# A change to a kernel

A Trainium2 kernel in raw Bass. Each change is traced through the code before it is run; then its result is given, and at the end why.

## The inputs

From the reference program:

~~~python
D_MODEL = 1024
BATCH = 1
SEQ = 512
DEPTH = 1
CTX_LEN = 256
GRID_W = 64
N_MIXERS = 2
EPS = 1e-6
N_MOD = 6
HG_EXPAND = 128
HG_HEADS = D_MODEL // HG_EXPAND
HG_DV = D_MODEL // HG_HEADS
HG_CHUNK = 64
N_HG_PROJ = 5
POOL_WINDOWS = (2, 4, 8, 16)
POOL_GROUPS = len(POOL_WINDOWS)
POOL_GDIM = D_MODEL // POOL_GROUPS
N_EXPERTS = 16
N_EXPERT_GROUPS = 4
EXPERTS_PER_GROUP = N_EXPERTS // N_EXPERT_GROUPS
TOP_K = 2
D_EXPERT = 256
DEPTH_2 = 2
CHUNK = 64
N_CONV_LAYERS = (DEPTH_2 + 1) // 2
N_GDN_LAYERS = DEPTH_2 // 2
CONV_WIDTH = 3
GDN_HEADS = 8
GDN_HEAD_DIM = D_MODEL // GDN_HEADS
GDN_QK_DIM = GDN_HEADS * GDN_HEAD_DIM
GDN_V_DIM = GDN_HEADS * GDN_HEAD_DIM
GDN_CONV_WIDTH = 4
GDN_IN_DIM = 2 * GDN_QK_DIM + 2 * GDN_V_DIM + 2 * GDN_HEADS
N_GROUPS = 8
EXPERTS_PER_GROUP_2 = 8
N_EXPERTS_2 = N_GROUPS * EXPERTS_PER_GROUP_2
D_EXPERT_2 = D_MODEL // 4
D_SHARED = D_MODEL // 2
MOE_BLOCK = 128
NORM_EPS = 1e-6
_drawn_inputs = setup_inputs
def setup_inputs(seed=0):
    out = dict(first_inputs(seed))
    for name, value in second_inputs(seed + 1).items():
        if name != "x":
            out[name + "_2"] = value
    return out
def setup_inputs(seed=0):
    import zlib
    import numpy as np
    out = dict(_drawn_inputs(seed))
    spreads = {}
    factors = {'ctx': 27.267,
     'c_ctx': 6.793,
     'hg_lb_bwd': 2.975,
     'gdn_norm_w_2': 14.11,
     'moe_group_b_2': 5.052,
     'moe_expert_b_2': 5.57,
     'hg_lb_fwd': 4.157}
    for name, (base, spread) in spreads.items():
        noise = np.random.default_rng([zlib.crc32(name.encode()), seed]).standard_normal(out[name].shape)
        drawn = base * np.exp(spread * noise) if base else spread * noise
        out[name] = __import__('jax').numpy.asarray(drawn.astype(out[name].dtype))
    for name, factor in factors.items():
        out[name] = (out[name] * factor).astype(out[name].dtype)
    return out
~~~

## The kernel

This version passes the check below. Parts that the changes do not touch are left out, as marked.

~~~python
F = 1024
# ... lines 2 to 8 stand in the diff
    f32 = mybir.dt.float32
    i32 = mybir.dt.int32
# ... lines 11 to 16 stand in the diff
        return ctx.enter_context(nc.sbuf_tensor(name, shape, dt))
    def sem(name):
        return ctx.enter_context(nc.semaphore(name))
    class Queue:
        def __init__(self, name, chained):
            self.sem, self.n, self.ops, self.chained, self.first = sem(name), 0, [], chained, []
            self.outer = []
        def put(self, fn, waits=(), mark=True):
            waits = list(waits) + self.first
            self.first = []
# ... lines 27 to 33 stand in the diff
                self.n += 1
                self.ops[-1][2] = (self.sem, 1)
            return (self.sem, self.n)
        def begin(self):
            self.last()
            self.outer.append((self.ops, self.n))
            self.ops = []
        def end(self, over):
            self.last()
            outer, before = self.outer.pop()
            made = [(self.sem, before, self.n - before)] if self.n > before else []
            def dmas(ops):
                for i in ops:
                    if i[0] is None:
                        yield from dmas(i[2])
                    elif i[2] and i[3] is not None:
                        yield (i[2][0], i[3], 16)
            made += dmas(self.ops)
            outer.append([None, over, self.ops, made])
            self.ops = outer
    PEQ, VEQ, ACQ, GPQ = Queue("s_pe", False), Queue("s_ve", True), Queue("s_ac", True), Queue("s_gp", True)
    SPQ = Queue("s_sp", False)
    QS = (SPQ, PEQ, VEQ, GPQ, ACQ)
    class Dma:
        def __init__(self, name, queue, n, once=False):
            self.q, self.sems, self.n, self.once = queue, [sem(f"{name}{i}") for i in range(n)], 0, once
        def put(self, fn, waits=()):
            s = self.sems[self.n % len(self.sems)]
            turn = self.n // len(self.sems)
            self.n += 1
            waits = list(waits) + ([(s, 16 * turn)] if turn else [])
            if self.q.chained and self.q.n:
# ... lines 66 to 72 stand in the diff
            return [(s, 16 * ((self.n - i + k - 1) // k)) for i, s in enumerate(self.sems) if self.n > i]
    RINGN = 8
    RD = Dma("d_ring", SPQ, RINGN)
    LD = Dma("d_ld", SPQ, 12)
    AD = Dma("d_act", ACQ, 8)
    GD = Dma("d_gp", GPQ, 8)
    def V(fn, *w):
        return VEQ.put(fn, w)
    def A(fn, *w):
        return ACQ.put(fn, w)
    def G(fn, *w):
        return GPQ.put(fn, w)
    def mm(o, l, r, st, sp, *w):
        PEQ.put(lambda e: e.matmul(o, l, r, start=st, stop=sp), w, mark=None)
    def tr(o, i, *w):
        PEQ.put(lambda e: e.transpose(o, i, ident[:, :]), w, mark=None)
    def act(o, i, f, *w, **kw):
        return A(lambda e: e.activation(o, i, f, **kw), *w)
    def tables():
        ACQ.put(lambda e: e.preload_act_table_set("natural_log_exp_and_others"), mark=False)
    def tt(Q, o, a, b, op, *w):
        return Q(lambda e: e.tensor_tensor(o, a, b, op), *w)
    def ts(Q, o, a, s1, s2, op0, op1, *w):
        if s2 is None:
# ... lines 97 to 104 left out
    def barrier():
        marks = [q.last() for q in (PEQ, VEQ, ACQ, GPQ)] + LD.marks() + AD.marks() + GD.marks()
        for q in (PEQ, VEQ, ACQ, GPQ):
            q.first = q.first + [m for m in marks if m[1]]
        return marks
# ... lines 110 to 116 stand in the diff
    ring = sb("ring", [128, RINGN * 2048])
    ar = sb("arena", [128, 32256])
# ... lines 119 to 129 left out
    cols = sb("cols", [128, 512])
    sc = sb("sc", [128, 24])
    mod1 = sb("mod1", [128, 96])
# ... lines 133 to 137 left out
    PS = ctx.enter_context(nc.psum_tensor("PS", [128, 8, 512], f32))
    def view(off, *shape):
        n = 1
        for s in shape:
            n *= s
        v = ar[:, off:off + n]
        if len(shape) == 1:
            return v
        names = "abcd"[:len(shape)]
        return v.rearrange(f"p ({' '.join(names)}) -> p {' '.join(names)}", **dict(zip(names, shape)))
    def part(off):
        return second[AR0 + off][:, :].rearrange("p (k n) -> p k n", k=8)
    def mm3(o, l, r, st, sp, *w):
        mm(o, l[0], r[0], st, False, *w)
        mm(o, l[1], r[0], False, False)
        mm(o, l[0], r[1], False, sp)
    def bc(a, *shape):
        return a.to_broadcast([a.shape[0], *shape])
    class Bank:
        def __init__(self, i):
            self.i, self.ap, self.free = i, PS[:, i, :], (VEQ.sem, 0)
# ... lines 159 to 167 left out
    class Unit:
        done = None
    class Ring:
        def __init__(self, slots, held):
            self.slots, self.n, self.held = slots, 0, held
        def load(self, src, k, reg=None):
# ... lines 174 to 179 left out
            waits = [lambda: before.done] if before else []
            dst = u.ap
            u.ready = RD.put(lambda e: e.dma_start(dst, src(e) if callable(src) else src), waits)
            return u
        def cols(self, w, c0):
            return self.load(w[:, c0:c0 + 256].rearrange("(k p) n -> p k n", p=128), 8)
    R = Ring(list(range(RINGN)), {})
    wread, wn = [[], []], [0]
    def two_parts_begin():
        R.slots, R.n = [0, 1, 2, 3], 0
        was = [lambda u=R.held[s]: u.done for s in (4, 5, 6, 7) if s in R.held]
        wread[:] = [was, was]
    def two_parts(un):
        i = wn[0] % 2
        wn[0] += 1
        hi, lo = (second[4 * 2048][:, (2 * i + j) * 2048:(2 * i + j + 1) * 2048].rearrange("p (k n) -> p k n", k=8) for j in range(2))
        jh = act(hi, un.ap, ACT.Copy, un.ready, *wread[i])
        un.done = tt(V, lo, un.ap, hi.bitcast(f32), ALU.subtract, jh, un.ready)
        return i, (hi, lo), (jh, un.done)
    def two_parts_end():
        for s_ in (4, 5, 6, 7):
            R.held[s_] = Unit()
            R.held[s_].done = PEQ.last()
        R.slots, R.n = [4, 5, 6, 7, 0, 1, 2, 3], 0
# ... lines 204 to 253 left out
    jl = LD.put(lambda e: e.dma_start(xl, I["x"][0].rearrange("(t p) d -> p t d", p=128)))
    BM, N1, N2, LF, LB, CC = 0, 48, 56, 64, 80, 96
    stage_in(0, BM, rows(I["b_mod"][0]))
    stage_in(0, N1, rows(I["norm1_g"][0]))
    stage_in(0, N2, rows(I["norm2_g"][0]))
    stage_in(0, LF, I["hg_lb_fwd"].rearrange("a (r p) -> (a r) p", p=128))
    stage_in(0, LB, I["hg_lb_bwd"].rearrange("a (r p) -> (a r) p", p=128))
    stage_in(0, CC, rows(I["c"][0]))
    stage_in(0, CC + 8, rows(I["c_ctx"]))
    stage_in(0, CC + 16, rows(I["c_2"][0]))
    stage_in(1, 0, I["ada_b_2"].rearrange("a (r p) -> (a r) p", p=128))
    stage_in(1, 96, I["conv_w_2"][0].rearrange("a (r p) -> (a r) p", p=128))
    stage_in(2, 0, I["gdn_conv_w_2"][0].rearrange("a (r p) -> (a r) p", p=128))
    stage_in(3, 0, I["norm_w_2"].rearrange("a b (r p) -> (a b r) p", p=128))
    stage_in(3, 64, rows(I["final_g"]))
# ... lines 269 to 271 left out
    b0.free = act(cols[:, :], b0.ap, ACT.Copy, PEQ.last())
    colA, colB, colC, colD = (cols[:, j * 128:(j + 1) * 128] for j in range(4))
    silu_c = act(sc[:, :], colA[:, CC:CC + 24], ACT.Silu)
    tables()
# ... lines 276 to 281 stand in the diff
    mread = [(PEQ.sem, 0)] * 2
    def mod_unit(w, u, which, nv, bias, dest, turn, ring_):
        un = ring_.cols(w, 256 * u)
        b = turn.get()
        for r_ in range(2):
            for j in range(4):
                mm(b.ap[32 * j:32 * j + 32, 0:256], crep[which][:, 4 * r_ + j, :], un.ap[:, 4 * r_ + j, :],
                   r_ == 0, r_ == 1, un.ready, crep_done, b.free)
        un.done = PEQ.last()
        i = mcount[0] % 2
        mcount[0] += 1
        b.free = j = act(mrows[i], b.ap[:, 0:256], ACT.Copy, un.done, mread[i])
        mod_flush()
        mpend.append(lambda: mod_turn(i, j, u, nv, bias, dest, turn))
    def mod_flush():
        while mpend:
            mlast[0] = mpend.pop()()
        return mlast[0]
    def mod_turn(i, j, u, nv, bias, dest, turn):
        b = turn.get()
# ... lines 302 to 304 left out
        t3 = mtmp[:, 0:2 * nv].rearrange("p (f v) -> p f v", v=nv)
        b.free = red(t3, b.ap[:, 0:256].rearrange("p (f j v) -> p f v j", j=4, v=32)[:, :, 0:nv, :], ALU.add, pk)
# ... lines 307 to 312 stand in the diff
        return rsqrt(dst[:, 0:len(tiles)], n, ACQ.last())
    def rsqrt(s, n, *w):
# ... lines 315 to 317 left out
    r = rstd_of(rs, [xc[:, t, :] for t in range(2)] + [xl[:, t, :] for t in range(4)], F, view(19456, F), jc, jl)
# ... lines 319 to 321 left out
    for u in range(8):
        mod_unit(I["w_mod"][0], u, 0, 2, colA[:, BM:BM + 48], m1, allb, R)
    mod_flush()
    ABS1 = small[:, 0:48]
    def ab(dst, g, mod, ch):
        stt(dst[:, 0:8], mod[:, 8 * ch + 8:8 * ch + 16], 1.0, g, ALU.add, ALU.mult)
        return cp(V, dst[:, 8:16], mod[:, 8 * ch:8 * ch + 8])
    ROWV = {}
    at = 0
    for name, src in (("gnorm", I["hg_gnorm"][0]), ("gdn_norm", I["gdn_norm_w_2"][0]), ("rb", I["router_b"]),
                      ("gb0", I["moe_group_b_2"][0]), ("eb0", I["moe_expert_b_2"][0]),
                      ("gb1", I["moe_group_b_2"][1]), ("eb1", I["moe_expert_b_2"][1]),
                      ("alog", I["gdn_a_log_2"][0]), ("dt", I["gdn_dt_bias_2"][0])):
        n = src.shape[0]
        ROWV[name] = vec[:, at:at + n]
        LD.put(lambda e, o=ROWV[name], s=src: e.dma_start(o, s.partition_broadcast(128)))
        at += n
    ab(ABS1[:, 0:16], colA[:, N1:N1 + 8], m1[:, :, 1], 0)
    ab1 = ab(ABS1[:, 16:32], colA[:, N1:N1 + 8], m1[:, :, 0], 0)
    hT = view(0, 8, 768)
    for k in range(8):
# ... lines 343 to 345 left out
        for t in range(4):
            tr(b2.ap[:, t * 128:(t + 1) * 128], xl[:, t, k * 128:(k + 1) * 128], b2.free)
# ... lines 348 to 353 stand in the diff
    j = VEQ.last()
    act(lt, nd, ACT.Abs, j)
# ... lines 356 to 358 left out
    tt(V, la, la, lt, ALU.add, j)
    tt(V, lbm, la, nd, ALU.subtract)
# ... lines 361 to 381 stand in the diff
    for ne, c_, nov, p in ((16, 128, 7, 128), (64, 40, 26, 104)):
        y_ds[ne] = o = nc.dram_tensor(f"y_d{ne}", ((ne + nov) * c_, F), f32, kind="Internal").ap()
        zd.append(GD.put(lambda e, o=o[ne * c_:, :], p=p: e.dma_start(
            o.rearrange("(t p) d -> p t d", p=p), bc(zrow[0:p].unsqueeze(1), o.shape[0] // p, F)), [zr]))
    P0 = 20480
    qt_, kt_, kd, qcz = [], [], [], []
    for o in (P0, 12288):
        qt_.append(view(o, 512))
        kt_.append(view(o + 512, 512))
        kd.append(view(o + 1024, 768))
        qcz.append(view(o + 1792, 8, 128))
    kdz = view(P0 + 2816, 12, 128)
    scT = [view(P0 + 4352, 4, 128), view(P0 + 4864, 4, 128)]
    Sall = view(P0 + 5376, 8, 128)
    Stm = view(P0 + 6400, 2, 128)
# ... lines 397 to 403 stand in the diff
    pb = Banks(banks[3:8])
    hgu = {}
    M_ = {}
    def step(g):
        next(g, None)
    def proj(it):
        h, d = it // 2, it % 2
        if it % 4 == 0:
            hgu["q"] = R.cols(w_in, 128 * h)
            hgu[0] = R.cols(w_in, 2 * F + 128 * h)
            hgu[1] = R.cols(w_in, 3 * F + 128 * h)
        off = 128 * (h % 2)
        un = hgu[d]
        for k in range(8):
            mm(banks[1].ap, un.ap[:, k, off:off + 128], hT[:, k, 256:768], k == 0, k == 7, un.ready, banks[1].free)
        yield
        for k in range(8):
            mm(banks[2].ap[:, 0:256], un.ap[:, k, off:off + 128], hT[:, k, 0:256], k == 0, k == 7, banks[2].free)
        un.done = PEQ.last()
        M_["z", it] = un.done
        yield
        if d == 0:
            un = hgu["q"]
# ... lines 427 to 431 left out
    def elem(it):
# ... lines 433 to 462 left out
        x4 = tt(G, ch(T[4]), bc(end, 12, 64), c5, ALU.subtract, cum)
# ... lines 464 to 477 left out
    def body(it):
# ... lines 479 to 487 left out
        pk = PEQ.last()
# ... lines 489 to 497 left out
        ba.free = k1 = cp(V, kz[64:128, 0:4, 1, :], a4[64:128])
        act(kz[0:64, 4:6, 0, :], b4[0:64], ACT.Copy, pk)
        bb.free = k2 = act(kz[64:128, 4:6, 1, :], b4[64:128], ACT.Copy)
        m, o, src = (mfi, mbi)[d], scT[d], bs.ap.rearrange("p (t c) -> p t c", c=128)
        bs.free = sco = V(lambda e, o=o, m=m, src=src: e.copy_predicated(o, bc(m[:, :].unsqueeze(1), 4, 128), src), ps_)
# ... lines 503 to 505 left out
        for s0 in (0, 4, 8):
            b = pb.get()
            part = order[s0:s0 + 4]
# ... lines 509 to 511 left out
            for x_, n in enumerate(part):
                s_ = s0 + x_
                kv = b.ap[:, x_ * 128:(x_ + 1) * 128]
                if s_ < 3:
                    dst = Stm[:, s_ % 2, :]
                else:
                    dst = Sall[:, s_ - 3 if d == 0 else 10 - s_, :]
                if s_ == 0:
                    st = cp(V, dst, kv, pk, pe)
                else:
                    st = stt(dst, prev, dec[i][:, n:n + 1], kv, ALU.mult, ALU.add, pk, M_["dec", it], pe)
                prev = dst
            b.free = st
        M_["st", it] = st
        yield
        b = pb.get()
        for p in range(4):
            o = b.ap[:, p * 128:(p + 1) * 128]
            mm(o, scT[d][:, p, :], v[:, 2 + p, hc], True, False, sco, b.free)
            for n in (2 * p, 2 * p + 1):
                mm(o, qcz[i][:, n, :], Sall[:, n, :], False, n % 2 == 1, st, *made)
        M_["pe", it] = pk = PEQ.last()
        yield
        b3 = b.ap.rearrange("p (t c) -> p t c", c=128)
        if d == 0:
            M_["o"] = b.free = act(og[:, :, hc], b3, ACT.Copy, pk, *zd)
        else:
            b.free = j = tt(V, og[:, :, hc], og[:, :, hc], b3, ALU.add, pk, M_["o"])
            for t in range(4):
                M_["o"] = act(view(16256, 128), og[:, t, hc], ACT.Square, j, accum_out=hs[:, t, h:h + 1])
# ... lines 542 to 553 stand in the diff
            pass
        if it == 0:
            for _ in elem(0):
                pass
    for it in range(16):
# ... lines 559 to 564 stand in the diff
        step(E)
# ... lines 566 to 572 stand in the diff
        step(B)
        step(P)
        ada_units(1)
        ada_units(1)
        step(B)
# ... lines 578 to 586 stand in the diff
                tr(b.ap[:, t * 128:(t + 1) * 128], src[:, t, k * 128:(k + 1) * 128], b.free, *w)
            j = PEQ.last()
            o = b.ap
            if ab is not None:
                o = full[:, k, :]
                if k % 2:
# ... lines 593 to 603 stand in the diff
        for k in range(8):
            b = turn.get()
# ... lines 606 to 608 left out
            o = dst[:, k, :]
            if ab is None:
                b.free = act(o, b.ap, ACT.Copy, pk) if k % 2 else cp(V, o, b.ap, pk)
            elif k % 2:
                b.free = act(o, b.ap, ACT.Identity, pk, jab, scale=ab[:, k:k + 1], bias=ab[:, 8 + k:9 + k])
            else:
                b.free = ts(V, o, b.ap, ab[:, k:k + 1], ab[:, 8 + k:9 + k], ALU.mult, ALU.add, pk)
            last.append(b.free)
# ... lines 617 to 621 left out
    def row_of(col, dst, diag, *w):
        d3 = diag.rearrange("p (k j) -> p k j", j=128)
        j = tt(G, d3, bc(ident[:, :].unsqueeze(1), 8, 128), bc(col.unsqueeze(2), 8, 128), ALU.mult, ACQ.last(), VEQ.last(), *w)
        for n in range(2):
            b = allb.get()
            mm(b.ap, ones[:, :], diag[:, n * 512:(n + 1) * 512], True, True, j, b.free)
# ... lines 628 to 635 stand in the diff
                nxt = two_parts(R.cols(w, 256 * u + 256))
            for p in range(2):
                b = allb.get()
                for t in (2 * p, 2 * p + 1):
                    c = slice(t * 128, (t + 1) * 128)
                    for k in range(8):
                        mm3(b.ap[:, (t % 2) * 256:(t % 2) * 256 + 256], (a[0][:, k, c], a[1][:, k, c]),
                            (wp[0][:, k, :], wp[1][:, k, :]), k == 0, k == 7, b.free, *jw, *marks[k])
                pk = PEQ.last()
                if p:
                    wread[i] = [pk]
                b.free = evac(u, p, b.ap.rearrange("p (t n) -> p t n", t=2), pk)
    abn = [[nrm[:, 32 * i + 16 * s:32 * i + 16 * s + 16] for s in range(2)] for i in range(2)]
    gts = [[small[:, 192 + 16 * i + 8 * s:200 + 16 * i + 8 * s] for s in range(2)] for i in range(2)]
    for i in range(2):
        for s in range(2):
            ab(abn[i][s], colD[:, 32 * i + 16 * s:32 * i + 16 * s + 8], m2[i], 3 * s)
            tt(V, gts[i][s], m2[i][:, 24 * s + 16:24 * s + 24], colD[:, 32 * i + 16 * s + 8:32 * i + 16 * s + 16], ALU.mult)
# ... lines 654 to 660 stand in the diff
        tt(V, o3, o3, bc(hs[:, t, :].unsqueeze(2), 8, 128), ALU.mult, j)
        tt(V, o3, o3, bc(ROWV["gnorm"].unsqueeze(1), 8, 128), ALU.mult)
    mo, jg = [], []
    def turn_gated(u):
        for k in (2 * u, 2 * u + 1):
            b = allb.get()
            for t in range(4):
                tr(b.ap[:, t * 128:(t + 1) * 128], og[:, t, k * 128:(k + 1) * 128], b.free, *jg[u])
            pk = PEQ.last()
            jh = act(oT[0][:, k, :], b.ap, ACT.Copy, pk)
# ... lines 671 to 696 stand in the diff
        cnt[0] += 1
        fr = tt(V, o, b, bc(grow[:, 256 * u:256 * u + 256].unsqueeze(1), 2, 256), ALU.mult, pk, gr)
# ... lines 699 to 707 stand in the diff
    XG = [view(16384 + 1024 * i, F) for i in range(3)]
    XGT = [view(19456 + 1024 * i, 8, 128) for i in range(2)]
# ... lines 710 to 712 left out
    YB = [view(23040 + 1024 * i, F) for i in range(2)]
    GROW, DIAG = view(25088, F), view(26112, F)
    SHA = view(27136, 4, 512)
    WR = view(29184, 8, 73)
    RTX = view(29768, 2048)
    RTY = view(31816, 64)
    def router_weights(layer, *w):
        NR = 16 if layer < 0 else 73
        o = wrt[:, 0:8 * NR].rearrange("p (k n) -> p k n", n=NR)
        if layer < 0:
            parts = ((o, I["router_w"]),)
        else:
            parts = ((o[:, :, 0:8], I["moe_group_w_2"][layer]), (o[:, :, 8:72], I["moe_expert_w_2"][layer]),
                     (o[:, :, 72:73], I["shared_gate_w_2"][layer]))
        return o, [LD.put(lambda e, o=o, s=s: e.dma_start(o, s.rearrange("(k p) n -> p k n", p=128),
                                                          allow_slow_non_contiguous=True), w) for o, s in parts]
    def moe(layer, NE, ab, wg, wu, wd, shared, gate_col, xn, after, router):
        G_ = 1 if layer < 0 else 2
        W, C, NTH, NOV = ((128, 128, 3, 7), (64, 40, 12, 26))[G_ - 1]
        NS, NV = NE // G_, NOV // G_
# ... lines 733 to 738 stand in the diff
            n = 1
            for s in shape:
# ... lines 741 to 743 left out
            assert rt[0] <= 14336
            return o if dt is None else o.bitcast(dt)
        wr, jw = router
        barrier()
        zx = [G(lambda e, o=o: e.memset(o, 0.0)) for o in XG][-1]
        xd = AD.put(lambda e: e.dma_start(xn_d.rearrange("(t p) d -> p t d", p=128), XN), [xn])
        bL = banks[7]
        def logits(k, j):
            mm(bL.ap[0:NR, :], wr[:, k, :], H2T[:, k, :], k == 0, k == 7, bL.free, j, *jw)
        transposed(XN, H2T, xn, ab=ab, turn=Banks(banks[0:6]), then=logits)
        LT = DIAG[0:NR, 0:512]
        pk_router = PEQ.last()
        bL.free = j = act(LT, bL.ap[0:NR, :], ACT.Copy, pk_router)
# ... lines 757 to 760 left out
        pk = PEQ.last()
        gr = row_of(gate_col, GROW, RTX[:, 0:1024], pk)
        if layer < 0:
            gr = row_of(colD[:, 64:72], view(27136, F), RTX[:, 1024:2048])
# ... lines 765 to 837 left out
        pk = PEQ.last()
# ... lines 839 to 853 left out
        b.free = VEQ.last()
# ... lines 855 to 884 left out
        pk = PEQ.last()
# ... lines 886 to 888 left out
        b.free = VEQ.last()
        ts(V, tz, tk, 0.0, 5000.0, ALU.is_equal, ALU.mult)
        idx_done = stt(idx, tk, -1.0, tz, ALU.add, ALU.add)
        def shared_steps():
# ... lines 893 to 898 left out
            for p in range(2):
                ug, uu = pair
                for f in range(2):
                    o = SHA[:, 2 * p + f, :]
                    for un in pair:
# ... lines 904 to 907 left out
                        if un is ug:
# ... lines 909 to 913 left out
                if p == 0:
                    pair = [RS.cols(sgw, 256), RS.cols(suw, 256)]
# ... lines 916 to 918 left out
            for t in range(4):
                for n in range(2):
                    b = allb.get()
                    for k in range(4):
                        un = dn[k // 2]
                        mm(b.ap, SHA[:, k, t * 128:(t + 1) * 128], un.ap[:, k % 2, n * 512:(n + 1) * 512],
                           k == 0, k == 3, un.ready, b.free, sh)
                    pk = PEQ.last()
# ... lines 927 to 932 stand in the diff
        def gather(n):
            i = n % 3
            gath[n] = (GD if n < NS else OD).put(lambda e: e.indirect_dma_start(
# ... lines 936 to 938 left out
        def turn(n):
# ... lines 940 to 946 left out
            for k in range(4):
                ba.free = ts(V, XGT[i][:, k, :], ba.ap[:, k * 128:(k + 1) * 128], ab[:, k:k + 1], ab[:, 8 + k:9 + k],
# ... lines 949 to 1031 left out
        S = shared_steps() if shared is not None else iter(())
        next(S, None)
        for n in range(NS):
# ... lines 1035 to 1039 left out
            if n + 1 < NS:
                turn(n + 1)
# ... lines 1042 to 1047 left out
            if n == 4 and layer < 1:
                ahead.append(router_weights(layer + 1, pk_router))
        hidden(NS - 1)
        for _ in S:
# ... lines 1052 to 1057 stand in the diff
        for q in QS:
            q.put(fetch, [ei_done], mark=False)
        for q in QS:
            q.begin()
        for j in range(NV):
# ... lines 1063 to 1066 left out
            turn(NS + j)
# ... lines 1068 to 1070 left out
            for q in QS:
                q.end(lambda e, j=j: count[e] > G_ * j)
        for q in QS:
# ... lines 1074 to 1079 stand in the diff
            bounds_check=NY - 1, oob_is_err=False), done) for i in range(8)]
        SPQ.first = SPQ.first + [gm[7]]
        a0s = [act(XN[:, t, :], ybuf[2 * t], ACT.Copy, gm[2 * t], scale=w12[:, t, 0:1])
               for t in range(4 if shared is None else 0)]
        def mix(t):
            if shared is None:
# ... lines 1086 to 1088 left out
            j = stt(XN[:, t, :], ybuf[2 * t + 1], w12[:, t, 1:2], XN[:, t, :], ALU.mult, ALU.add, gm[2 * t + 1], *([a0] if shared is None else []))
            if layer < 0:
                tt(V, XN[:, t, :], XN[:, t, :], GROW, ALU.mult, gr)
                j = tt(V, x[:, t, :], x[:, t, :], XN[:, t, :], ALU.add)
                return square(t, x[:, t, :], 0, j)
# ... lines 1094 to 1100 stand in the diff
        return rsqrt(ss, F)
    def post(grow, gr, *w):
        def f(t, r):
            stt(XN[:, t, :], XN[:, t, :], rs[:, t:t + 1], grow, ALU.mult, ALU.mult, r, gr)
            return tt(V, x[:, t, :], x[:, t, :], XN[:, t, :], ALU.add, *w)
        return f
    def norm_x(t, r):
        return act(XN[:, t, :], x[:, t, :], ACT.Copy, r, scale=rs[:, 4 + t:5 + t])
    def tiles(first, second, after):
        m, j = {}, None
        for i in range(4 + 2):
            if i < 4:
                m[i] = first(i)
            if 0 <= i - 1 < 4:
                j = second(i - 1, m[i - 1])
                if after:
                    m[i - 1] = after(i - 1, j)
            if after and 0 <= i - 2 < 4:
                j = norm_x(i - 2, m[i - 2])
        return j
    def again(t, j):
        return square(t, x[:, t, :], 4, j)
    def x_tile(t):
        return square(t, x[:, t, :], 4, VEQ.last())
    for t in range(4):
# ... lines 1126 to 1144 stand in the diff
        if n + 1 < len(todo):
            nxt = two_parts(cols_of(n + 1))
        bs = [allb.get(), allb.get()]
        for f, b in enumerate(bs):
            c = slice(f * 128, (f + 1) * 128)
            for k in range(8):
                mm3(b.ap, (wp[0][:, k, c], wp[1][:, k, c]), (hc2[0][:, k, :], hc2[1][:, k, :]), k == 0, k == 7,
                    b.free, *jw, *h0[k])
            pk = PEQ.last()
            if f:
                wread[i] = [pk]
            ft = 2 * p + f
            u, y = U[f], YT[:, ft, :]
            if s == 1:
                jcg[f] = b.free = act(CG[f], b.ap, ACT.Copy, pk, ju[f])
# ... lines 1160 to 1164 left out
            else:
                b.free = j = tt(V, y, y, b.ap, ALU.mult, pk)
                jh = act(y2[0][:, ft, :], y, ACT.Copy, j, h0[7][1])
                yj.append((jh, tt(V, y2[1][:, ft, :], y, y2[0][:, ft, :].bitcast(f32), ALU.subtract, jh)))
    gr = row_of(gts[0][0], GROW, DIAG)
    def keep_rows(u, p, b, pk):
        o = XN[:, 2 * p:2 * p + 2, 256 * u:256 * u + 256]
        return act(o, b, ACT.Copy, pk) if p else cp(V, o, b, pk)
# ... lines 1173 to 1182 stand in the diff
    hg_done = transposed(XN, hG, xn, ab=abn[1][0])
    barrier()
    wi = I["gdn_in_w_2"][0]
    z = view(0, 4, F)
    WBA = view(28672, 8, 16)
    jb = LD.put(lambda e: e.dma_start(WBA, wi[:, 4096:4112].rearrange("(k p) n -> p k n", p=128)), barrier())
    Uu = view(4096, 4, F)
    nwT = view(12288, 8, 512)
    qdT = view(16384, 8, 512)
    kde = view(20480, 4, F)
    atT = view(24576, 8, 256)
    tail = [28800]
    def tl(*shape):
# ... lines 1196 to 1200 left out
        assert tail[0] <= 32256
# ... lines 1202 to 1206 left out
    pk = PEQ.last()
    ba = tl(4, 16)
    b.free = cp(V, ba, b.ap[:, 0:64].rearrange("p (t n) -> p t n", n=16), pk)
# ... lines 1210 to 1227 left out
    pk = PEQ.last()
    cp(V, gc.rearrange("p t h -> p (t h)"), b.ap[:, 0:32], pk)
    b.free = j = tt(V, gk.rearrange("p t h -> p (t h)"), b.ap[:, 32:64], gc.rearrange("p t h -> p (t h)"), ALU.subtract)
# ... lines 1231 to 1235 left out
    R.slots, R.n = [0, 1, 2, 3], 0
# ... lines 1237 to 1247 left out
    held = [R.held[s] for s in (4, 5, 6, 7)]
    freed = [lambda u=u: u.done for u in held]
    for q in (VEQ, ACQ, GPQ):
        q.first = q.first + freed
    Ts = [[rtl(512) for _ in range(3)] for _ in range(2)]
    XP = rtl(512)
    bv, bk = rtl(4, 128), rtl(4, 128)
    DC, DS, NN, NT, P2, PT, P4, XQ, XX, MM, YY = (rtl(4, 64) for _ in range(11))
    DCs = [rtl(4, 64) for _ in range(2)]
# ... lines 1257 to 1260 left out
    HV = (slice(0, 64), slice(64, 128))
    b3 = lambda b: b.ap.rearrange("p (t c) -> p t c", c=128)
    c3 = lambda b: b.ap[:, 0:256].rearrange("p (t c) -> p t c", c=64)
# ... lines 1264 to 1269 stand in the diff
                gdu[s] = R.cols(wi, F * s + 128 * h)
        off = 128 * (h % 2)
        conv, taps = [], []
        def tap(b, dst, ft, pk):
            j = act(dst, b.ap, ACT.Copy, pk, *H_.get(("read", h - 2), []), scale=gcw(3, ft))
            yield
            for i in (2, 1, 0):
                w = 3 - i
                j = stt(dst[:, w:512], b.ap[:, 0:512 - w], gcw(i, ft), dst[:, w:512], ALU.mult, ALU.add, j)
# ... lines 1279 to 1281 left out
            conv.append(j)
        for s, dst in enumerate(Ts[h % 2]):
            un, ft = gdu[s], 8 * s + h
            b = pbk.get()
            for k in range(8):
                mm(b.ap, un.ap[:, k, off:off + 128], hG[:, k, :], k == 0, k == 7, un.ready, b.free)
# ... lines 1288 to 1294 left out
        for _ in range(4):
# ... lines 1296 to 1299 left out
    def norm(h):
# ... lines 1301 to 1311 left out
        b.free = act(qdT[:, h, :], b.ap, ACT.Exp, j)
# ... lines 1313 to 1315 left out
        for n, (sc_, eb) in enumerate(((128.0, 1), (1.0, 0))):
            dst = Ts[h % 2][n]
# ... lines 1318 to 1339 left out
        pk = PEQ.last()
        b.free = cp(V, dst, c3(b), pk)
        return b.free
    def sol(h):
# ... lines 1344 to 1362 left out
        bk2.free = jn = tt(V, NN, c3(bk2), DS, ALU.mult, ps_)
        bq.free = j = tt(V, XQ, c3(bq), DX, ALU.mult)
# ... lines 1365 to 1369 left out
        pk = PEQ.last()
# ... lines 1371 to 1376 left out
        b.free = j2 = cp(V, P2, c3(b), p1)
        p2 = quads(b2, DC, PT)
        yield
        b2.free = j2t = cp(V, NT, c3(b2), p2)
# ... lines 1381 to 1385 left out
        bvr.free = tt(V, bv, b3(bvr), bc(beta[:, :, h:h + 1], 4, 128), ALU.mult, pk, end)
        yield
        j4 = cp(V, P4, c3(bP4), j4)
        bP4.free = tt(V, XX, XX, P4, ALU.add)
# ... lines 1390 to 1393 left out
        b.free = jx = tt(V, XX, XX, c3(b), ALU.add, p1)
        bkr.free = rv = tt(V, kde[:, :, hc], b3(bkr), bc(gk[:, :, h:h + 1], 4, 128), ALU.mult)
# ... lines 1396 to 1398 left out
        b.free = jm = tt(V, XX, XX, c3(b), ALU.subtract, p1)
        for i in (1, 2, 3):
            jmt = turned(XX, MM, jm)
            jl = tt(V, DC, NN, m3(levc[i]), ALU.mult)
# ... lines 1403 to 1416 left out
        pk = PEQ.last()
        b.free = act(Uu[:, :, hc], b3(b), ACT.Copy, pk)
# ... lines 1419 to 1426 left out
    def gates():
        for u in range(4):
            un = R.cols(wi, 3 * F + 256 * u)
# ... lines 1430 to 1442 left out
        for t in range(4):
            o = z[:, t, :].rearrange("p (h d) -> p h d", d=128)
            tt(G, o, o, bc(ROWV["gdn_norm"].unsqueeze(1), 8, 128), ALU.mult, ACQ.last())
        tables()
    for _ in pre(0):
        pass
    N, P = norm(0), pre(1)
    for _ in P:
        next(N, None)
    for _ in N:
        pass
    Z = gates()
    for h in range(8):
        N = norm(h + 1) if h < 7 else iter(())
        P = pre(h + 2) if h < 6 else Z
        for _ in sol(h):
            next(N, None)
            next(P, None)
        for g in (N, P if h != 6 else ()):
# ... lines 1462 to 1467 stand in the diff
    s3 = lambda a: a.rearrange("p (h d) -> p h d", d=128)
    js = [fill(Sp[0], 0.0)] * 2
    hh_ = [slice(0, 512), slice(512, 1024)]
    hd = lambda h: slice(128 * h, 128 * h + 128)
# ... lines 1472 to 1474 left out
    def read_out(p, Q, Q2):
        j = act(sq, oR[:, p, :], ACT.Square, VEQ.last())
        red(hs[:, p, :], s3(sq), ALU.add, j)
        j = rsqrt(hs[:, p, :], 128, VEQ.last())
        tt(Q, s3(oR[:, p, :]), s3(oR[:, p, :]), bc(hs[:, p, :].unsqueeze(2), 8, 128), ALU.mult, j)
        return tt(Q2, oR[:, p, :], oR[:, p, :], z[:, p, :], ALU.mult)
    for n in range(8):
        p, off = n // 2, 64 * (n % 2)
        half = slice(off, off + 64)
        cs = slice(64 * n, 64 * n + 64)
# ... lines 1485 to 1496 left out
        for f in range(2):
            jn[f] = tt(V, vn[half, hh_[f]], A_[f][half, :], Uu[half, p, hh_[f]], ALU.add, pa[f], *po.get((n - 2, f), []))
            fr["A", n % 2, f] = [jn[f]]
            for h in range(4 * f, 4 * f + 4):
                mm(B_[f][:, loc(h)], kde[half, p, hd(h)], vn[half, hd(h)], True, True, jn[f], *fr.get(("B", f), []))
            pb_[f] = PEQ.last()
        for f in range(2):
            js[f] = tt(V, Sx[:, hh_[f]], Sd[:, hh_[f]], B_[f], ALU.add, pb_[f], jsd[f], *po.get((n - 1, f), []))
            fr["B", f] = [js[f]]
            for h in range(4 * f, 4 * f + 4):
                mm(C_[f][half, loc(h)], qdT[:, h, cs], Sn[:, hd(h)], True, False, *fr.get(("C", f), []))
                mm(C_[f][half, loc(h)], atT[half, h, p * 64:(p + 1) * 64], vn[half, hd(h)], False, True)
            k_ = PEQ.last()
            po[n, f] = [k_]
            fr["C", f] = [act(oR[half, p, hh_[f]], C_[f][half, :], ACT.Copy, k_)]
        if n % 2 and n < 7:
            jz = read_out(p, G, G)
    jz2 = read_out(3, V, V)
# ... lines 1515 to 1520 stand in the diff
        R.held[s] = Unit()
# ... lines 1522 to 1535 stand in the diff
        def waits_of(eng, waits, seen):
            need = {}
            for w in waits:
# ... lines 1539 to 1545 left out
        def run(eng, ops, seen):
            for op in ops:
                if op[0] is None:
                    _, over, inner, made = op
# ... lines 1550 to 1553 left out
                    with eng.Else():
                        for s, before, n in made:
                            if before:
# ... lines 1557 to 1565 stand in the diff
            run(eng, q.ops, {})
            for s, n in tailw:
# ... lines 1568 to 1571 left out
    block.vector(emit(VEQ))
# ... lines 1573 to 1575 left out
_INS = ["x", "c", "ctx", "c_ctx", "w_mod", "b_mod", "norm1_g", "norm2_g", "hg_w_in", "hg_lb_fwd", "hg_lb_bwd",
        "hg_gnorm", "hg_w_out", "router_w", "router_b", "moe_w_gate", "moe_w_up", "moe_w_down", "final_g", "c_2",
        "ada_w_2", "ada_b_2", "norm_w_2", "conv_in_w_2", "conv_w_2", "conv_out_w_2", "gdn_in_w_2", "gdn_conv_w_2",
        "gdn_a_log_2", "gdn_dt_bias_2", "gdn_norm_w_2", "gdn_out_w_2", "moe_group_w_2", "moe_group_b_2",
# ... lines 1580 to 1596 left out
~~~

## The check

Each version is built for the chip and then run in the instruction-level simulator with its race detector on. The run must end, and the outputs must be finite and agree with the reference within bounds. A version can fail by a data race, a semaphore race, a deadlock, NaN or inf, wrong values, a read of memory that it has not written, or a refusal by the build. The simulator fills memory that was never written with NaN and refuses most reads of bytes that still belong to an earlier tile.

## Change 1, to the kernel above

~~~diff
--- before.py
+++ after.py
@@ -2,7 +2,7 @@
 NTOK = 512
 NCTX = 256
 EPS = 1e-6
-def program(nc, I, out):
+def program(nc, I, out, dump=None, trace=None):
     import concourse.bass as bass
     from concourse import mybir
     from contextlib import ExitStack
@@ -11,6 +11,7 @@
     ACT = mybir.ActivationFunctionType
     ALU = mybir.AluOpType
     AX = mybir.AxisListType.X
+    PH = ['start']
     ctx = ExitStack()
     ctx.__enter__()
     def sb(name, shape, dt=f32):
@@ -27,7 +28,7 @@
             if self.chained and self.n:
                 waits.append((self.sem, self.n))
             self.n += bool(mark)
-            self.ops.append([fn, waits, (self.sem, 1) if mark else mark, None])
+            self.ops.append([fn, waits, (self.sem, 1) if mark else mark, None, PH[0]])
             return (self.sem, self.n)
         def last(self):
             if self.ops and self.ops[-1][0] is not None and self.ops[-1][2] is None:
@@ -66,7 +67,7 @@
                 waits.append((self.q.sem, self.q.n))
             waits += self.q.first
             self.q.first = []
-            self.q.ops.append([fn, waits, (s, 16), None if self.once else 16 * turn])
+            self.q.ops.append([fn, waits, (s, 16), None if self.once else 16 * turn, PH[0]])
             return (s, 16 * (turn + 1))
         def marks(self):
             k = len(self.sems)
@@ -110,7 +111,8 @@
     f32r = mybir.dt.float32r
     second = {}
     AR0 = RINGN * 2048
-    for at, n in ((4 * 2048, 4 * 2048), *((AR0 + o, 4096) for o in (6144, 8192, 12288, 16384, 18432, 20480, 27136))):
+    for at, n in ((4 * 2048, 4 * 2048), *((AR0 + o, 4096) for o in (6144, 8192, 12288, 16384, 18432, 20480, 27136)),
+                  *((AR0 + o, 6144) for o in (0, 17408, 23552))):
         with nc.sbuf_tensor(f"before{at}", [128, at], f32):
             with nc.sbuf_tensor(f"second{at}", [128, n], f32r) as second[at]:
                 pass
@@ -276,6 +278,7 @@
     zc = [V(lambda e, o=o: e.memset(o, 0.0)) for o in crep][-1]
     cp(V, crep[0][:, :, 0:2], sc[:, 0:16].rearrange("p (v k) -> p k v", k=8), silu_c, zc)
     crep_done = cp(V, crep[1][:, :, 0], sc[:, 16:24])
+    PH[0] = 'mod1'
     mrows = [view(15616 + 256 * i, 256) for i in range(2)]
     mtmp = view(16128, 4)
     mcount, mpend, mlast = [0], [], [None]
@@ -307,6 +310,7 @@
         return tt(V, dest[:, 2 * u:2 * u + 2, :], t3, bc(bias[:, 2 * u:2 * u + 2].unsqueeze(2), 2, nv), ALU.add)
     m1 = mod1[:, :].rearrange("p (f v) -> p f v", v=2)
     m2 = [mod2[:, 48 * i:48 * i + 48] for i in range(2)]
+    PH[0] = 'norm1'
     def rstd_of(dst, tiles, n, scratch, *w):
         for i, t in enumerate(tiles):
             act(scratch, t, ACT.Square, *w, accum_out=dst[:, i:i + 1])
@@ -348,6 +352,9 @@
         pk = PEQ.last()
         b.free = ts(V, hT[:, k, 0:256], b.ap[:, 0:256], ABS1[:, k:k + 1], ABS1[:, 8 + k:9 + k], ALU.mult, ALU.add, pk, consts)
         b2.free = act(hT[:, k, 256:768], b2.ap, ACT.Identity, pk, ab1, consts, scale=ABS1[:, 16 + k:17 + k], bias=ABS1[:, 24 + k:25 + k])
+    w_in = I["hg_w_in"][0]
+    two_parts_begin()
+    nxt = two_parts(R.cols(w_in, F))
     nd, la, lbm, lt = (lbc[:, 16 * i:16 * i + 16] for i in range(4))
     for d, c0 in enumerate((LF, LB)):
         tt(V, nd[:, 8 * d:8 * d + 8], colA[:, c0 + 8:c0 + 16], colA[:, c0:c0 + 8], ALU.subtract)
@@ -361,21 +368,31 @@
     ts(V, la, la, -1.0, None, ALU.mult, None)
     ts(V, lbm, lbm, -1.0, None, ALU.mult, None)
     barrier()
-    w_in = I["hg_w_in"][0]
+    PH[0] = 'vg'
     v = view(6144, 6, F)
     sg = view(12288, 4, F)
     og = view(16384, 4, F)
+    h2 = part(17408), part(23552)
+    jh2 = []
+    for k in range(8):
+        jh = act(h2[0][:, k, :], hT[:, k, :], ACT.Copy)
+        jh2.append((jh, tt(V, h2[1][:, k, :], hT[:, k, :], h2[0][:, k, :].bitcast(f32), ALU.subtract, jh)))
     for u in range(4):
-        un = R.cols(w_in, F + 256 * u)
+        i, wp, jw = nxt
+        if u < 3:
+            nxt = two_parts(R.cols(w_in, F + 256 * u + 256))
         for p in range(3):
             b = allb.get()
             for t in (2 * p, 2 * p + 1):
+                c = slice(t * 128, (t + 1) * 128)
                 for k in range(8):
-                    mm(b.ap[:, (t % 2) * 256:(t % 2) * 256 + 256], hT[:, k, t * 128:(t + 1) * 128], un.ap[:, k, :],
-                       k == 0, k == 7, un.ready, b.free)
+                    mm3(b.ap[:, (t % 2) * 256:(t % 2) * 256 + 256], (h2[0][:, k, c], h2[1][:, k, c]),
+                        (wp[0][:, k, :], wp[1][:, k, :]), k == 0, k == 7, b.free, *jw, *jh2[k])
             pk = PEQ.last()
+            if p == 2:
+                wread[i] = [pk]
             b.free = cp(V, v[:, 2 * p:2 * p + 2, 256 * u:256 * u + 256], b.ap.rearrange("p (t n) -> p t n", t=2), pk)
-        un.done = pk
+    two_parts_end()
     zrow = view(16384, F)
     zr = fill(zrow, 0.0)
     y_ds, zd = {}, []
@@ -397,7 +414,7 @@
     qT = view(P0 + 6656, 512)
     T = [view(P0 + 7168 + 768 * i, 768) for i in range(6)]
     assert P0 + 7168 + 768 * 6 <= 32256
-    zz = [G(lambda e, o=o: e.memset(o, 0.0)) for o in (qcz[0], qcz[1], kdz, scT[0], scT[1])][-1]
+    zz = [G(lambda e, o=o: e.memset(o, 0.0), PEQ.last()) for o in (qcz[0], qcz[1], kdz, scT[0], scT[1])][-1]
     dec = [small[:, 80:92], small[:, 160:172]]
     ch = lambda a: a.rearrange("p (n c) -> p n c", c=64)
     hs = small[:, 96:128].rearrange("p (t h) -> p t h", h=8)
@@ -542,12 +559,13 @@
         yield
     ada = [(-1, u) for u in range(8, 24)] + [(i, u) for i in range(2) for u in range(24)]
     def ada_units(n):
-        for _ in range(n):
+        for _ in range(min(n, len(ada))):
             i, u = ada.pop(0)
             if i < 0:
                 mod_unit(I["w_mod"][0], u, 0, 2, colA[:, BM:BM + 48], m1, pb, RA)
             else:
                 mod_unit(I["ada_w_2"][i], u, 1, 1, colB[:, 48 * i:48 * i + 48], m2[i].unsqueeze(2), pb, RA)
+    PH[0] = 'hgrn'
     R.slots, R.n = [0, 1, 2, 3, 4, 5], 0
     for it in (0, 1):
         for _ in proj(it):
@@ -559,6 +577,17 @@
         B = body(it)
         E = elem(it + 1) if it < 15 else iter(())
         P = proj(it + 2) if it < 14 else iter(())
+        if it == 15:
+            assert not ada
+            mod_flush()
+            hg2 = part(27136), part(0)[:, :, 256:768]
+            jg2 = []
+            for k in range(8):
+                jh = act(hg2[0][:, k, :], hT[:, k, 256:768], ACT.Copy, M_["ve", 15], M_["ge", 15])
+                jg2.append((jh, tt(V, hg2[1][:, k, :], hT[:, k, 256:768], hg2[0][:, k, :].bitcast(f32), ALU.subtract,
+                                   jh, M_["z", 15])))
+            two_parts_begin()
+            nxt = two_parts(R.cols(w_in, 4 * F))
         step(E)
         step(B)
         step(B)
@@ -566,7 +595,7 @@
         step(P)
         step(E)
         step(B)
-        ada_units(1)
+        ada_units(2)
         step(P)
         step(E)
         ada_units(1)
@@ -578,9 +607,18 @@
     mod_flush()
     ab(ABS1[:, 32:48], colA[:, N2:N2 + 8], m1[:, :, 0], 3)
     barrier()
-    two_parts_begin()
+    if dump:
+        dump("o", og)
+    PH[0] = 'hgout'
     def transposed2(src, dst, *w, ab=None, full=None):
-        marks, jab = [], VEQ.last()
+        marks, jab, pend = [], VEQ.last(), []
+        def rest():
+            k, b, o, j = pend.pop(0)
+            jh = act(dst[0][:, k, :], o, ACT.Copy, j)
+            jl = tt(V, dst[1][:, k, :], o, dst[0][:, k, :].bitcast(f32), ALU.subtract, jh)
+            if ab is None:
+                b.free = jl
+            marks.append((jh, jl))
         for k in range(8):
             b = allb.get()
             for t in range(4):
@@ -593,11 +631,10 @@
                     b.free = j = act(o, b.ap, ACT.Identity, j, jab, scale=ab[:, k:k + 1], bias=ab[:, 8 + k:9 + k])
                 else:
                     b.free = j = ts(V, o, b.ap, ab[:, k:k + 1], ab[:, 8 + k:9 + k], ALU.mult, ALU.add, j)
-            jh = act(dst[0][:, k, :], o, ACT.Copy, j)
-            jl = tt(V, dst[1][:, k, :], o, dst[0][:, k, :].bitcast(f32), ALU.subtract, jh)
-            if ab is None:
-                b.free = jl
-            marks.append((jh, jl))
+            pend.append((k, b, o, j))
+            if k:
+                rest()
+        rest()
         return marks
     def transposed(src, dst, *w, ab=None, turn=allb, then=None):
         last, jab = [], VEQ.last()
@@ -628,8 +665,8 @@
             pk = PEQ.last()
             b.free = act(dst[:, n * 512:(n + 1) * 512], b.ap, ACT.Copy, pk)
         return b.free
-    def out_proj(a, w, evac, marks):
-        nxt = two_parts(R.cols(w, 0))
+    def out_proj(a, w, evac, marks, nxt=None):
+        nxt = nxt or two_parts(R.cols(w, 0))
         for u in range(4):
             i, wp, jw = nxt
             if u < 3:
@@ -654,7 +691,7 @@
     oT = part(6144), part(20480)
     x = view(0, 4, F)
     grow = view(25600, F)
-    gr = row_of(m1[:, 16:24, 0], grow, view(26624, F))
+    gr = row_of(m1[:, 16:24, 0], grow, view(10240, F))
     j = rsqrt(small[:, 96:128], 128)
     for t in range(4):
         o3 = og[:, t, :].rearrange("p (h d) -> p h d", d=128)
@@ -671,26 +708,29 @@
             b.free = tt(V, oT[1][:, k, :], b.ap, oT[0][:, k, :].bitcast(f32), ALU.subtract, jh)
             mo.append((jh, b.free))
     for u in range(4):
-        un = R.cols(w_in, 4 * F + 256 * u)
+        i, wp, jw = nxt
+        nxt = two_parts(R.cols(w_in, 4 * F + 256 * u + 256) if u < 3 else R.cols(I["hg_w_out"][0], 0))
         js = []
         for p in range(2):
             b = allb.get()
             for t in (2 * p, 2 * p + 1):
+                c = slice(t * 128, (t + 1) * 128)
                 for k in range(8):
-                    mm(b.ap[:, (t % 2) * 256:(t % 2) * 256 + 256], hT[:, k, 256 + t * 128:256 + (t + 1) * 128],
-                       un.ap[:, k, :], k == 0, k == 7, un.ready, b.free)
+                    mm3(b.ap[:, (t % 2) * 256:(t % 2) * 256 + 256], (hg2[0][:, k, c], hg2[1][:, k, c]),
+                        (wp[0][:, k, :], wp[1][:, k, :]), k == 0, k == 7, b.free, *jw, *jg2[k])
             pk = PEQ.last()
+            if p:
+                wread[i] = [pk]
             c = slice(256 * u, 256 * u + 256)
             b.free = act(sg[:, 2 * p:2 * p + 2, c], b.ap.rearrange("p (t n) -> p t n", t=2), ACT.Silu, pk)
             js.append(tt(V, og[:, 2 * p:2 * p + 2, c], og[:, 2 * p:2 * p + 2, c], sg[:, 2 * p:2 * p + 2, c], ALU.mult, b.free))
         jg.append(js)
-        un.done = pk
         if u:
             turn_gated(u - 1)
     jx = LD.put(lambda e: e.dma_start(x, I["x"][0].rearrange("(t p) d -> p t d", p=128)), [PEQ.last()])
     turn_gated(3)
     tables()
-    tmpo = view(27648, 2, 2, 256)
+    tmpo = view(11264, 2, 2, 256)
     cnt = [0]
     def add_gated(u, p, b, pk):
         o = tmpo[:, cnt[0] % 2]
@@ -699,9 +739,11 @@
         xs = x[:, 2 * p:2 * p + 2, 256 * u:256 * u + 256]
         tt(V, xs, xs, o, ALU.add, jx)
         return fr
-    out_proj(oT, I["hg_w_out"][0], add_gated, mo)
+    out_proj(oT, I["hg_w_out"][0], add_gated, mo, nxt)
     two_parts_end()
     barrier()
+    if dump:
+        dump("x1", x)
     xn_d = nc.dram_tensor("xn_d", (NTOK, F), f32, kind="Internal").ap()
     XN, H2T = view(4096, 4, F), view(8192, 8, 512)
     RT0 = 12288
@@ -733,6 +775,7 @@
         NB, y_d = NS + NV, y_ds[NE]
         NY = (NE + NOV) * C
         th = thr[:, 16:16 + NTH] if G_ == 1 else thr[:, 0:NTH]
+        PH[0] = f'moe{layer}r'
         NR = 16 if layer < 0 else 73
         rt = [RT0]
         def tmp(*shape, dt=None):
@@ -927,6 +970,7 @@
                     o = XN[:, t, n * 512:(n + 1) * 512]
                     b.free = ts(V, o, b.ap, sgate[:, t:t + 1], None, ALU.mult, None, pk, xd)
                     yield
+        PH[0] = f'moe{layer}b'
         free = dict(xg=[zx] * 3, xgt=[zx] * 2, at=[zx] * 2, yb=[None] * 2, sg=[zx] * 2, aa=[zx] * 2)
         gath, st = {}, {}
         OD = Dma(f"d_ov{layer + 1}_", GPQ, NV, once=True)
@@ -1052,6 +1096,7 @@
             pass
         loads(NS - 1, (2,))
         down(NS - 1)
+        PH[0] = f'moe{layer}o'
         barrier()
         def fetch(e):
             count[e] = e.value_load(nvi[0:1, 0:1], min_val=0, max_val=NOV)
@@ -1074,6 +1119,7 @@
             q.end(lambda e: count[e] > 0)
         tables()
         done = barrier()
+        PH[0] = f'moe{layer}c'
         ybuf = [view(o + 1024 * i, F) for o in (8192, 16384) for i in range(4)]
         gm = [GD.put(lambda e, i=i: e.indirect_dma_start(
             out=ybuf[i], out_offset=None, in_=y_d, in_offset=bass.IndirectOffsetOnAxis(ap=yi[:, i // 2, i % 2:i % 2 + 1], axis=0),
@@ -1094,7 +1140,11 @@
             return square(t, XN[:, t, :], 0, j)
         def final(t, r):
             return stt(x[:, t, :], x[:, t, :], rs[:, t:t + 1], view(27136, F), ALU.mult, ALU.mult, r, gr)
-        return tiles(mix, final if layer < 0 else post(GROW, gr), after)
+        def stored(t, r):
+            j = last_(t, r)
+            AD.put(lambda e: e.dma_start(out[0, t * 128:(t + 1) * 128, :], x[:, t, :]), [j])
+        last_ = post(GROW, gr)
+        return tiles(mix, final if layer < 0 else last_ if after else stored, after)
     def square(t, src, c, *w):
         ss = rs[:, c + t:c + t + 1]
         act(DIAG, src, ACT.Square, *w, accum_out=ss)
@@ -1126,19 +1176,22 @@
         xn = norm_x(t, x_tile(t))
     ahead = [router_weights(-1)]
     xn = moe(-1, 16, ABS1[:, 32:48], I["moe_w_gate"][0], I["moe_w_up"][0], I["moe_w_down"][0], None, m1[:, 40:48, 0], xn, again, ahead[-1])
+    if dump:
+        dump("x2", x)
+    PH[0] = 'conv'
     two_parts_begin()
     hc2 = part(18432), part(27136)
+    wc = I["conv_in_w_2"][0]
+    nxt = two_parts(R.cols(wc, F))
     h0 = transposed2(XN, hc2, xn, ab=abn[0][0], full=H2T)
     YT = view(12288, 8, 512)
     y2 = part(8192), part(12288)
     CG = [view(16384 + 512 * i, 512) for i in range(2)]
     U = [view(17408 + 512 * i, 512) for i in range(2)]
-    wc = I["conv_in_w_2"][0]
     cw = lambda i, f: colB[:, 96 + 8 * i + f:97 + 8 * i + f]
     yj = []
     todo = [(p, s) for p in range(4) for s in (1, 2, 0)]
     cols_of = lambda n: R.cols(wc, F * todo[n][1] + 256 * todo[n][0])
-    nxt = two_parts(cols_of(0))
     jcg, ju = [None] * 2, [h0[7][1]] * 2
     for n, (p, s) in enumerate(todo):
         i, wp, jw = nxt
@@ -1173,10 +1226,15 @@
     out_proj(y2, I["conv_out_w_2"][0], keep_rows, yj)
     two_parts_end()
     xn = tiles(lambda t: square(t, XN[:, t, :], 0, VEQ.last()), post(GROW, gr), again)
+    if dump:
+        dump("x3", x)
     def moe2(i, xn, after):
         return moe(i, 64, abn[i][1], I["moe_w_gate_2"][i], I["moe_w_up_2"][i], I["moe_w_down_2"][i],
             (I["shared_w_gate_2"][i], I["shared_w_up_2"][i], I["shared_w_down_2"][i]), gts[i][1], xn, after, ahead[-1])
     xn = moe2(0, xn, again)
+    if dump:
+        dump("x4", x)
+    PH[0] = 'gdn0'
     x_d = nc.dram_tensor("x_d", (NTOK, F), f32, kind="Internal").ap()
     xs = AD.put(lambda e: e.dma_start(x_d.rearrange("(t p) d -> p t d", p=128), x), [VEQ.last()])
     hG = H2T
@@ -1264,6 +1322,7 @@
     m3 = lambda m: bc(m[:, :].unsqueeze(1), 4, 64)
     pbk, nbk, sbk = Banks(banks[0:2]), Banks(banks[2:3]), Banks(banks[3:8])
     H_ = {}
+    PH[0] = 'head'
     def pre(h):
         if h % 2 == 0:
             for s in range(3):
@@ -1462,6 +1521,7 @@
             for _ in g:
                 pass
     barrier()
+    PH[0] = 'rec'
     oR = view(8192, 4, F)
     Sp = [ring[:, 8192 + 1024 * i:9216 + 1024 * i] for i in range(2)]
     Sd, vn, sq = (ring[:, 10240 + 1024 * i:11264 + 1024 * i] for i in range(3))
@@ -1515,6 +1575,9 @@
     for b in banks:
         b.free = VEQ.last()
     barrier()
+    if dump:
+        dump("og", oR)
+    PH[0] = 'gdnout'
     end = barrier()
     x2 = LD.put(lambda e: e.dma_start(x, x_d.rearrange("(t p) d -> p t d", p=128)), end)
     for s in (4, 5, 6, 7):
@@ -1522,14 +1585,16 @@
         R.held[s].done = end
     two_parts_begin()
     OT = part(12288), part(16384)
+    first = two_parts(R.cols(I["gdn_out_w_2"][0], 0))
     mo = transposed2(oR, OT, jz, jz2)
     j = barrier()
     gr = row_of(gts[1][0], GROW, DIAG)
-    out_proj(OT, I["gdn_out_w_2"][0], keep_rows, mo)
+    out_proj(OT, I["gdn_out_w_2"][0], keep_rows, mo, first)
     two_parts_end()
     xn = tiles(lambda t: square(t, XN[:, t, :], 0, VEQ.last()), post(GROW, gr, x2), again)
+    if dump:
+        dump("x5", x)
     moe2(1, xn, None)
-    fin = AD.put(lambda e: e.dma_start(out[0].rearrange("(t p) d -> p t d", p=128), x), [VEQ.last()])
     block = ctx.enter_context(nc.Block())
     ends = AD.marks()
     def emit(q, tailw=()):
@@ -1557,9 +1622,11 @@
                                 eng.wait_ge(s, before)
                             eng.sem_inc(s, n)
                     continue
-                fn, waits, inc, _ = op
+                fn, waits, inc, _, ph = op
                 waits_of(eng, waits, seen)
                 i = fn(eng)
+                if trace and i is not None:
+                    trace(i, ph)
                 if inc:
                     i.then_inc(*inc)
         def go(eng):
~~~

### Trace

1. Hunks in order.
- `program` gains `dump=None, trace=None`; `PH` is a one-element list, and each op record gets `PH[0]` as a fifth field.
- Three alias tensors of 6144 floats are added at arena 0, 17408 and 23552.
- `two_parts_begin()` and the first `two_parts` move before the vg barrier. The vg matmuls become `mm3` over `h2` = arena 17408..23552 and 23552..29696.
- The `zz` memsets wait on `PEQ.last()`.
- `ada_units` is capped, and one call becomes 2.
- At `it == 15`, `hg2` = arena 27136..31232 and 0..6144 (columns 256:768) is written, and the first gate weight is split.
- `transposed2` delays its split by one k.
- The gate loop uses `mm3` and prefetches `hg_w_out`; `out_proj` takes `nxt`.
- The diag of `row_of` moves to 10240, `tmpo` to 11264.
- `stored` writes the output per tile.
- conv and gdnout split their first weight earlier.

2. Does the fifth field break a consumer? Group records are still `[None, over, self.ops, made]`, and `run` tests `op[0] is None` before `_, over, inner, made = op`. Ordinary ops meet `fn, waits, inc, _, ph = op`. `dmas` reads indices 0, 2 and 3. Both shapes match.

3. Aliases. The keys 16384, 33792 and 39936 are new. The end of the last is (39936+6144)*4 = 184320 bytes, below ring plus arena at 194560. With k=8, `part(17408)` has n=768, equal to `hT`'s row. Both operands of each `mm3` product are f32r; the hi part is an ACT write and the lo part a VectorE write, SBUF only.

4. First early split. Eight mod units filled ring slots 0..7. `was` holds the dones of 4..7, and `act(hi, ...)` waits on them and on `un.ready`. The load into slot 0 waits for `before.done`. Buffers go i=0 (before), i=1 at u=0, i=0 at u=1 behind `wread[0]=[pk]` of u=0, and i=1 at u=2 behind u=1. u=3 loads nothing. `two_parts_end` gives 4..7 a done of `PEQ.last()`.

5. vg arena. The barrier precedes the `h2` writes, so older readers are finished. `v` is 6144..12288, `zrow` 16384..17408 and `h2` starts at 17408, so the zero DMAs, which may run long, touch none of it. `mm3` carries `*jh2[k]`, both marks. Each bank holds two t groups one after the other; the second `start` clears bits only after the first group is complete, which the PSUM page of the Trainium skill permits, since data are not cleared.

6. Who overwrites `h2` afterwards? The GpSimd memsets at 22272 and beyond have no other link to PE: `G(..., PEQ.last())` supplies it. VectorE's last `cp` of `v` waited on the last pk. ACT's `og` write waits a later pk, and matmuls complete in order. The ACT lines of `elem` are left out; those that evacuate a projection must wait for a later PE mark. The GpSimd hazard is the one the added wait closes.

7. Ada count. 16+48 = 64 units. Per trip 2+1+1+1 = 5; after `it=11` there are 60, and in `it=12` the last 4 go, the cap making the fifth empty. `assert not ada` holds at 15. `mrows`: unit n flushes n-1 after its own copy, so `mread[i]` of n-2 is known.

8. Do extra units wrap the five banks of `pb` while `body` holds one? A unit takes two banks, its own and the flush's. `body` visibly holds `b` across the yield after `M_["pe", it]`. There are five `step(B)`; no drain of B follows the last. If the yields match the steps, state ends step 3, pe ends step 4 and evacuation is step 5. Steps 4 to 5 have two units, four banks, leaving the held one alone. Steps 3 to 4 now have three units, six gets, but `b.free = st` is already set there. The early yields of `body` are left out; were there one fewer, the held bank would lie across six gets and be reused. That stays as residual risk.

9. `it == 15`, high part. 27136..31232 covers `qT`, `T[0..3]` and most of `T[4]` (30720..31488). These are temporaries of `elem`, whose last trip ran at it=14. ACT waits on `M_["ve", 15]` and `M_["ge", 15]`; its own reads are chained. The assignments of those marks are in left-out lines. The printed `body` touches `scT`, `kdz`, `qcz`, `Sall`, `Stm`, all below 27136.

10. Low part in place over `hT`. ACT reads `hT` first and the subtract waits jh. PE readers: `proj(15)` is the last, and `M_["z", 15]` follows its last `hT` matmul; `proj(14)`, q included, is earlier in PE's order. The subtract reads and writes the same element.

11. Ring at it 15. Slots 4 and 5 come by `was`. For 6 and 7, if `RA` did not share `held`, ACT had still copied each mod unit after `un.done`, so it has seen those reads. The split waits only on work put earlier, its own load (`un.ready`) and PE's reads among it, so in-order queues cannot close a cycle.

12. Gate loop. wn is 4, so i=0; u=0 takes i=1, u=1 i=0, u=2 i=1, u=3 i=0 for `hg_w_out`, each behind the pk of the previous reader. `out_proj` starts with i=0 and makes i=1 behind u=3's pk. Arena: oT 6144..10240 and 20480..24576, diag 10240..11264, tmpo 11264..12288, sg to 16384, og to 20480, grow 25600..26624, hg2 from 27136: disjoint. The `x` load over 0..4096 waits `PEQ.last()` after u=3's matmuls.

13. `transposed2`. With `ab is None`, `b.free` is set one k later; eight banks and eight k mean no reuse before `rest()`. The final `rest()` gives eight marks, so `h0[7][1]` exists.

14. conv. `todo[0]` is (0,1), so the column is F, matching `R.cols(wc, F)`. ACT already passed the moe `done` barrier, which covers the PE readers of slots 4..7. In gdnout, `held[s].done = end` puts the barrier marks on the split, covering `Sp`, `Sd`, `vn`, `sq`. The SP load is not ordered by `j = barrier()` in either order; it waits on its slot and stands behind the `x2` load, which waits for `end`.

15. `stored`. t is a function argument, so the lambda binds per tile. The DMA waits for j, VectorE's last write of `x[:, t, :]`. ACT blocked there has already issued mix(t+1), and j needs only the earlier r, so no cycle. `ends = AD.marks()` comes later and includes the four stores. `post(GROW, gr)` for layer -1 only builds a closure.

16. Weighing. No printed line gives a certain fault. The riskiest new access is the `hg2` write during the last trip, over live scratch and `hT`; `M_["ve", 15], M_["ge", 15]` and `M_["z", 15]` close it. What could still fail is a bank reuse in step 8 or an unseen PE read of a `T` buffer, both races. The forecast is a pass.

Verdict before the run: it passes the check (chance of passing: 84 in 100).

### Result

The version passed the check.

## Why change 1 passed

A near version failed with a data race:

~~~text
PsumBankConflict: PSUM bank conflict (core 0): DVE READ(PS) and the earlier Activation READ(PS) both use PSUM bank 4, partitions 0-31, and nothing orders them: the earlier instruction is Activation instruction #100 and engine DVE is only synchronized with Activation instructions through #99.
Prior Instruction I-26242 : ACT Activation wait:S[s_ac]>=99 out=[dt.float32@arena_set+15872:[[32256, 128], [1, 256]]] in=[dt.float32@PS_set+2048:[[4096, 128], [1, 256]], 0, 1, 0] func=ActivationFunctionType.Copy  update:S[s_ac]++1
[cut]
~~~

From that version to this one:

~~~diff
--- before.py
+++ after.py
@@ -596,5 +596,5 @@
         step(E)
         step(B)
-        ada_units(1)
+        ada_units(2)
         step(P)
         step(E)
@@ -603,5 +603,5 @@
         step(P)
         ada_units(1)
-        ada_units(2)
+        ada_units(1)
         step(B)
     mod_flush()
~~~

The place that could most easily have broken is the five-bank turn `pb = Banks(banks[3:8])`, shared by `body` and `mod_unit`. `body` takes `b = pb.get()`, yields after `M_["pe", it]`, and sets `b.free` only when the next `step(B)` evacuates. Each unit takes two banks, its own and the flushed one's. This version has `ada_units(1)` twice in that gap: four gets, so the held bank is not reached.

The near version had `ada_units(1)` and `ada_units(2)` there: six gets. The fifth is the held bank, still carrying its old `free`, so the third unit's matmuls overwrite it. The message fits: offset 2048 is bank 4, and the copy goes to arena 15872, `mrows[1]`. The DVE read is likely `tt(V, og...)` at `it == 1`, whose third late unit has i = 1. The flush ties DVE to Activation through #99, the second unit's copy (likely), while the third's is #100.

Moving the extra unit up puts six gets between the third and fourth `step(B)`, where `b.free = st` is already set if the unseen yields match. The rule comes from code (a bank must not come round before its `free` is renewed) and message; the PSUM page lists two engines reading one bank and quadrant together as a collision.

On a chip. No chip run of this version is shown, and a pass in the simulator leaves that open.

The trace in hindsight. The forecast was right. Step 8 decided it: it found the held bank, four gets in the late gap and six in the earlier one. Its recount holds: 2+1+1+1 units per trip, five `step(B)`. One omission there: the first ada unit finds `mpend` empty and takes one bank.

Step 8 rested on unseen yields of `body`; the pass and the near failure in the late gap settle that doubt. Step 6's claim of "no other link to PE" rests on the unseen `fill`, since the zero DMAs on the same queue wait for `zr`. Steps 6 and 9 also lean on left-out lines of `elem`, and step 9 on the unseen assignments of `M_["ve", 15]` and `M_["ge", 15]`; this simulator run raised no race there. The mark of step 10, `M_["z", it] = un.done`, is printed in `proj`.

To carry over. When units that draw on a rotating bank list are moved between generator steps, count the gets between a bank's `get()` and the line that renews its `free`, and compare with the list's length.
